# A change to a kernel

A Trainium2 kernel in Tile. Each change is traced through the code before it is run; then its result is given, and at the end why.

## The reference

~~~python
import math
import jax, jax.numpy as jnp
from jax import lax
import numpy as np
D_MODEL = 1024
BATCH = 1
SEQ = 2048
DEPTH = 1
HEAD_DIM = 64
CONV_WIDTH = D_MODEL // 2
CONV_GROUPS = CONV_WIDTH // HEAD_DIM
CONV_K = 3
LRU_WIDTH = D_MODEL
LRU_HEADS = LRU_WIDTH // HEAD_DIM
LRU_CONV_K = 4
LRU_C = 8.0
MIX_WIDTH = CONV_WIDTH + LRU_WIDTH
IN_COLS = 3 * CONV_WIDTH + 2 * LRU_WIDTH
D_FF = 4 * D_MODEL
EPS = 1e-6
kernel_name = "hymba_style_shortconv_rglru_block"
def rmsnorm(x, g):
    xf = x.astype(jnp.float32)
    y = xf * lax.rsqrt(jnp.mean(xf * xf, axis=-1, keepdims=True) + EPS)
    return (y * g.astype(jnp.float32)).astype(x.dtype)
def causal_dwconv(x, w):
    k_len = w.shape[0]
    s = x.shape[1]
    xp = jnp.pad(x, ((0, 0), (k_len - 1, 0), (0, 0)))
    y = w[0] * xp[:, 0:s]
    for k in range(1, k_len):
        y = y + w[k] * xp[:, k:k + s]
    return y
def block_diag_linear(x, w, b):
    bt, s, _ = x.shape
    xh = x.reshape(bt, s, LRU_HEADS, HEAD_DIM)
    y = jnp.einsum('bshi,hij->bshj', xh, w).reshape(bt, s, LRU_WIDTH)
    return y + b
def rg_lru(x, w_a, b_a, w_x, b_x, lam):
    r = jax.nn.sigmoid(block_diag_linear(x, w_a, b_a).astype(jnp.float32))
    i = jax.nn.sigmoid(block_diag_linear(x, w_x, b_x).astype(jnp.float32))
    log_a = -LRU_C * r * jax.nn.softplus(-lam.astype(jnp.float32))
    a = jnp.exp(log_a)
    mult = jnp.sqrt(-jnp.expm1(2.0 * log_a))
    bx = mult * (i * x.astype(jnp.float32))
    def combine(lhs, rhs):
        a1, b1 = lhs
        a2, b2 = rhs
        return a1 * a2, a2 * b1 + b2
    _, h = lax.associative_scan(combine, (a, bx), axis=1)
    return h.astype(x.dtype)
def setup_inputs(seed: int = 0) -> dict:
    key = jax.random.key(seed)
    ks = jax.random.split(key, 20)
    L = DEPTH
    nrm = jax.random.normal
    x = nrm(ks[0], (BATCH, SEQ, D_MODEL), jnp.float32)
    norm_mix_g = 1.0 + 0.02 * nrm(ks[1], (L, D_MODEL), jnp.float32)
    w_in = nrm(ks[2], (L, D_MODEL, IN_COLS), jnp.float32) * D_MODEL ** -0.5
    conv_w = nrm(ks[3], (L, CONV_K, CONV_WIDTH), jnp.float32) * CONV_K ** -0.5
    rnn_conv_w = nrm(ks[4], (L, LRU_CONV_K, LRU_WIDTH), jnp.float32) * LRU_CONV_K ** -0.5
    rnn_conv_b = 0.01 * nrm(ks[5], (L, LRU_WIDTH), jnp.float32)
    w_a = nrm(ks[6], (L, LRU_HEADS, HEAD_DIM, HEAD_DIM), jnp.float32) * HEAD_DIM ** -0.5
    b_a = 0.01 * nrm(ks[7], (L, LRU_WIDTH), jnp.float32)
    w_x = nrm(ks[8], (L, LRU_HEADS, HEAD_DIM, HEAD_DIM), jnp.float32) * HEAD_DIM ** -0.5
    b_x = 0.01 * nrm(ks[9], (L, LRU_WIDTH), jnp.float32)
    a_c = jax.random.uniform(ks[10], (L, LRU_WIDTH), jnp.float32, 0.9, 0.999)
    s = a_c ** (1.0 / LRU_C)
    lru_lambda = jnp.log(s) - jnp.log1p(-s)
    g_norm_conv = 1.0 + 0.02 * nrm(ks[11], (L, CONV_WIDTH), jnp.float32)
    g_norm_rnn = 1.0 + 0.02 * nrm(ks[12], (L, LRU_WIDTH), jnp.float32)
    w_out = nrm(ks[13], (L, MIX_WIDTH, D_MODEL), jnp.float32) * MIX_WIDTH ** -0.5
    norm_mlp_g = 1.0 + 0.02 * nrm(ks[14], (L, D_MODEL), jnp.float32)
    w_mlp_in = nrm(ks[15], (L, D_MODEL, D_FF), jnp.float32) * D_MODEL ** -0.5
    w_mlp_out = nrm(ks[16], (L, D_FF, D_MODEL), jnp.float32) * D_FF ** -0.5
    final_norm_g = 1.0 + 0.02 * nrm(ks[17], (D_MODEL,), jnp.float32)
    return {"x": x, "norm_mix_g": norm_mix_g, "w_in": w_in, "conv_w": conv_w,
            "rnn_conv_w": rnn_conv_w, "rnn_conv_b": rnn_conv_b,
            "w_a": w_a, "b_a": b_a, "w_x": w_x, "b_x": b_x,
            "lru_lambda": lru_lambda, "g_norm_conv": g_norm_conv,
            "g_norm_rnn": g_norm_rnn, "w_out": w_out, "norm_mlp_g": norm_mlp_g,
            "w_mlp_in": w_mlp_in, "w_mlp_out": w_mlp_out,
            "final_norm_g": final_norm_g}
def reference(x, norm_mix_g, w_in, conv_w, rnn_conv_w, rnn_conv_b, w_a, b_a,
              w_x, b_x, lru_lambda, g_norm_conv, g_norm_rnn, w_out,
              norm_mlp_g, w_mlp_in, w_mlp_out, final_norm_g):
    split_pts = [CONV_WIDTH, 2 * CONV_WIDTH, 3 * CONV_WIDTH,
                 3 * CONV_WIDTH + LRU_WIDTH]
    for l in range(DEPTH):
        h = rmsnorm(x, norm_mix_g[l])
        u = jnp.einsum('bsd,dc->bsc', h, w_in[l])
        gate_b, gate_c, v, x_r, g = jnp.split(u, split_pts, axis=-1)
        y_conv = gate_b * causal_dwconv(gate_c * v, conv_w[l])
        xr = causal_dwconv(x_r, rnn_conv_w[l]) + rnn_conv_b[l]
        y_rnn = rg_lru(xr, w_a[l], b_a[l], w_x[l], b_x[l], lru_lambda[l])
        y_rnn = y_rnn * jax.nn.gelu(g)
        y = jnp.concatenate([rmsnorm(y_conv, g_norm_conv[l]),
                             rmsnorm(y_rnn, g_norm_rnn[l])], axis=-1)
        x = x + jnp.einsum('bsc,cd->bsd', y, w_out[l])
        h = rmsnorm(x, norm_mlp_g[l])
        z = jnp.square(jax.nn.relu(jnp.einsum('bsd,df->bsf', h, w_mlp_in[l])))
        x = x + jnp.einsum('bsf,fd->bsd', z, w_mlp_out[l])
    return rmsnorm(x, final_norm_g)
_drawn_inputs = setup_inputs
def setup_inputs(seed=0):
    import zlib
    import numpy as np
    out = dict(_drawn_inputs(seed))
    spreads = {}
    factors = {'b_a': 28.086,
     'b_x': 21.869,
     'g_norm_conv': 82.129,
     'g_norm_rnn': 62.939,
     'norm_mlp_g': 13.776,
     'final_norm_g': 23.358}
    for name, (base, spread) in spreads.items():
        noise = np.random.default_rng([zlib.crc32(name.encode()), seed]).standard_normal(out[name].shape)
        drawn = base * np.exp(spread * noise) if base else spread * noise
        out[name] = __import__('jax').numpy.asarray(drawn.astype(out[name].dtype))
    for name, factor in factors.items():
        out[name] = (out[name] * factor).astype(out[name].dtype)
    return out
~~~

## The kernel

This version passes the check below. Parts that the changes do not touch are left out, as marked.

~~~python
from contextlib import ExitStack
import concourse.bass as bass
import concourse.tile as tile
from concourse import mybir
from concourse._compat import with_exitstack
from concourse.masks import make_identity
F32 = mybir.dt.float32
F32R = mybir.dt.float32r
AF = mybir.ActivationFunctionType
ALU = mybir.AluOpType
MUL, ADD, SUB, MAX = ALU.mult, ALU.add, ALU.subtract, ALU.max
P = 128
SEQ = 2048
D = 1024
KD = D // P
TB = 512
NB = SEQ // TB
NT = TB // P
NLRU = 8
NCONV = 4
COL_B, COL_C, COL_V, COL_X, COL_G = 0, 512, 1024, 1536, 2560
DFF = 4096
NS = DFF // 512
EPS = 1e-6
TSLOTS = 23
WSLOTS = 15
WARM = 6
AHEAD = 1
OUT_AHEAD = 2
# ... lines 30 to 33 left out
FETCHW = 4
LEADW = 2
ORDER = (1, 2, 6, 5, 7, 3, 4)
STEPS = {1: (0,), 2: (1,), 6: (2,), 5: (3,), 7: (4,)}
GROUPS = [("x%d" % p, COL_X + 256 * p, "g%d" % p, COL_G + 256 * p) for p in range(4)]
GROUPS += [("c%d" % p, COL_C + 256 * p, "v%d" % p, COL_V + 256 * p) for p in range(2)]
GROUPS += [("b0", COL_B, "b1", COL_B + 256)]
NG = len(GROUPS)
ROWS = [
# ... lines 43 to 67 left out
):
    nc = tc.nc
    V = nc.vector
# ... lines 71 to 73 left out
    w1 = w_mlp_in[0]
    w2 = w_mlp_out[0]
    outf = out[0]
    cp = ctx.enter_context(tc.tile_pool(name="cp", bufs=1))
    hp = ctx.enter_context(tc.tile_pool(name="hp", bufs=2))
    tp = ctx.enter_context(tc.tile_pool(name="tp", bufs=TSLOTS))
    wp = ctx.enter_context(tc.tile_pool(name="wp", bufs=WSLOTS))
    xp = ctx.enter_context(tc.tile_pool(name="xp", bufs=4))
    gp = ctx.enter_context(tc.tile_pool(name="gp", bufs=1))
    sp = ctx.enter_context(tc.tile_pool(name="sp", bufs=4))
    dp = ctx.enter_context(
        tc.tile_pool(name="dp", bufs=2, space=bass.MemoryType.DRAM)
    )
    psp = ctx.enter_context(
        tc.tile_pool(name="psp", bufs=4, space=bass.MemoryType.PSUM)
    )
    def temp(name, shape=(P, 2, TB), dt=F32):
        return tp.tile(list(shape), dt, tag="t", name=name)
    def wtile(name, shape=(P, 2, TB), dt=F32):
        return wp.tile(list(shape), dt, tag="w", name=name)
    def psum(name, shape=(P, 2, TB)):
        return psp.tile(list(shape), F32, tag="ps", name=name)
    def wide(name, extra=0):
        return xp.tile([P, 2, 2 * TB + extra], F32, tag="x", name=name)
    def duo(name, shape):
        t = xp.tile([P, 2] + list(shape[1:]), F32, tag="x", name=name)
        return [t[:, 0], t[:, 1]]
    def quad(name, shape, dt=F32):
        t = hp.tile([P, 4] + list(shape[1:]), dt, tag="h", name=name)
        return [t[:, n] for n in range(4)]
    def small(name):
        return sp.tile([P, NT], F32, tag=name, name=name)
    def load(dst, src):
        nc.sync.dma_start(dst, src)
    def spill(nm, t, queue=None):
        d = dp.tile(list(t.shape), F32, name="d_" + nm)
        (queue or nc.sync).dma_start(d, t)
        return d
    def spill_r(nm, t, queue):
        d = dp.tile(list(t.shape), F32, name="d_" + nm)
        queue.dma_start(d, t.bitcast(F32))
        return d
    def refill(nm, d, new=None):
        t = (new or temp)(nm, tuple(d.shape))
        nc.sync.dma_start(t, d)
        return t
    WSHAPE = (P, 4, 256)
    def halves(w, col):
        v = w[:, col : col + 256].rearrange("(k p) c -> p k c", p=P)
        return [v[:, 0:4, :], v[:, 4:8, :]]
    def rows_of(w, row):
        v = w[row : row + 256, :].rearrange("(j p) n -> p j n", p=P)
        return [v[:, 0:1, :], v[:, 1:2, :]]
# ... lines 127 to 140 left out
    def round_off(hi, src, lo):
        nc.scalar.copy(hi, src)
        latest[0] = V.tensor_tensor(lo, src, hi.bitcast(F32), SUB).ins
    latest = [None]
    def split_new(src, new, nm):
        shape = list(src.shape)
        hi = new(nm + "_hi", shape, F32R)
        lo = new(nm + "_lo", shape, F32R)
        round_off(hi, src, lo)
        return hi, lo
    def load_unit(u):
        if u < len(units) and u not in raws and u not in splits:
            nm, srcs, shape, _ = units[u]
            tiles = []
            for s in srcs:
                r = wtile("raw", shape)
                load(r, s)
                tiles.append(r)
            raws[u] = tiles
    def split_unit(u):
        if u >= len(units) or u in splits:
            return
        load_unit(u)
        rs = raws.pop(u)
        n = units[u][3]
        pairs = [split_new(r, wtile, "w") for r in rs]
# ... lines 167 to 172 left out
    def take(nm, ahead=AHEAD):
        u = cursor[0]
        assert units[u][0] == nm, (units[u][0], nm)
        cursor[0] += 1
        split_unit(u)
        for v in range(u + 1, u + ahead + 1):
            load_unit(v)
        if ahead:
            load_unit(u + ahead + 1)
        for v in range(u + 1, u + ahead + 1):
            split_unit(v)
        return splits.pop(u)
    def passes(s, m):
        return [(s[0], m[0]), (s[0], m[1]), (s[1], m[0])]
    def mm_cols(ps, w, h, j, ks):
        for k in ks:
            pl = passes(w, h(k))
            for i, (ws, hs) in enumerate(pl):
                nc.tensor.matmul(
                    ps[:, j, :],
                    ws[k // 4][:, k % 4, j * P : (j + 1) * P],
                    hs,
                    start=k == 0 and i == 0,
                    stop=k == KD - 1 and i == len(pl) - 1,
                )
    def col_products(nm, w, h):
        ps = psum("ps_" + nm[0])
        for ks in (range(4), range(4, KD)):
            for j in range(2):
                mm_cols(ps, w, h, j, ks)
        return ps
    def mm_rows(ps, y, w, j, t, first, final):
        pl = passes(y, w)
        for i, (ys, ws) in enumerate(pl):
            for half in range(2):
                nc.tensor.matmul(
                    ps[:, half, :],
                    ys[:, j, t * P : (t + 1) * P],
                    ws[j][:, 0, half * 512 : (half + 1) * 512],
                    start=first and i == 0,
                    stop=final and i == len(pl) - 1,
                )
    ident = cp.tile([P, P], F32, name="ident")
    make_identity(nc, ident)
    ones = cp.tile([P, P], F32, name="ones")
# ... lines 218 to 220 left out
    def x_rows(b, th, dh):
        r0 = b * TB + th * 256
        return x[r0 : r0 + 256, dh * 512 : dh * 512 + 512].rearrange(
            "(t p) d -> p t d", p=P
        )
    def load_x(b, ths=(0, 1)):
        for th in ths:
            for dh in range(2):
                xt[b, th, dh] = temp("x")
                load(xt[b, th, dh], x_rows(b, th, dh))
    def load_xt(b, qs=range(4)):
        for q in qs:
            xtt[b, q] = temp("xT")
            src = x_t[q * 256 : q * 256 + 256, b * TB : b * TB + TB]
            load(xtt[b, q], src.rearrange("(k p) s -> p k s", p=P))
    def load_xt_part(b, th):
        for q in range(2):
            r = temp("xT", (P, 4, 256))
            c0 = b * TB + th * 256
            src = x_t[q * 512 : q * 512 + 512, c0 : c0 + 256]
            xtt[b, q, th] = r
            load(r, src.rearrange("(k p) s -> p k s", p=P))
    def x_half(b, t, dh):
        return xt[b, t // 2, dh][:, t % 2, :]
    def gain(src):
        g = temp("gain", (P, D))
        load(g, src[None, :].broadcast_to([P, D]))
        return g
# ... lines 249 to 253 left out
    prm = cp.tile([P, o], F32, name="prm")
    def par(nm, i):
        return prm[:, off[nm] + i : off[nm] + i + 1]
# ... lines 257 to 263 left out
    warm = cp.tile([P, 1], F32, name="warm")
# ... lines 265 to 280 left out
    HALF = [slice(0, 512), slice(512, D)]
    def norm_tile(b, t, g):
# ... lines 283 to 293 left out
        return xs, root
    def squares(b, ts):
        s2 = [small("s2_%d" % i)[:, : len(ts)] for i in range(2)]
        for i in range(2):
            for k, t in enumerate(ts):
                xv = x_half(b, t, i)
                nc.scalar.activation(xv, xv, AF.Square, accum_out=s2[i][:, k : k + 1])
        return s2
    def norm_rows(s2, n, rs=None):
        if rs is None:
            rs = small("rs_x")[:, :n]
        V.tensor_add(s2[0], s2[0], s2[1])
        rstd_of(rs, s2[0], n)
        return rs
    def diagonal(rs, n):
        diag = temp("diag", (P, n, P))
        for k in range(n):
            V.tensor_scalar(diag[:, k, :], ident, rs[:, k : k + 1], None, MUL)
        return diag
    def spread(rs, n, diag=None):
        if diag is None:
            diag = diagonal(rs, n)
        ps = psum("bc", (P, n * P))
        nc.tensor.matmul(ps, ones, diag.rearrange("p n q -> p (n q)"), start=True, stop=True)
        return ps
    def scale_rows(r, k0, bc, n):
        for k in range(n):
            V.scalar_tensor_tensor(r[:, k, :], r[:, k, :], par("norm_mix_g", k0 + k), bc, MUL, MUL)
# ... lines 322 to 324 left out
    ):
        h0 = (
            hp.tile([P, KD, TB], F32R, tag="h", name="h_hi"),
            hp.tile([P, KD, TB], F32R, tag="h", name="h_lo"),
# ... lines 329 to 336 left out
        def first(th, q, ns=range(3)):
            for n in ns:
                a, b = ((0, 0), (0, 1), (1, 0))[n]
                for j in range(2):
                    for k in range(4):
                        nc.tensor.matmul(
                            start_x[:, j, 256 * th : 256 * th + 256],
                            w_first[a][q][:, k, j * P : (j + 1) * P],
                            h0[b][:, 4 * q + k, 256 * th : 256 * th + 256],
                            start=q == 0 and n == 0 and k == 0,
                            stop=q == 1 and n == 2 and k == 3,
                        )
# ... lines 349 to 369 left out
    l_neg = cp.tile(L8, F32, name="l_neg")
    l_abs = cp.tile(L8, F32, name="l_abs")
    l_u = cp.tile(L8, F32, name="l_u")
    l_d = cp.tile(L8, F32, name="l_d")
    l_w = cp.tile(L8, F32, name="l_w")
    l_w2 = cp.tile(L8, F32, name="l_w2")
    l_s = cp.tile(L8, F32, name="l_s")
    sp4 = cp.tile(L8, F32, name="sp4")
    sp8 = cp.tile(L8, F32, name="sp8")
# ... lines 379 to 393 left out
    halo = cp.tile([P, NLRU, 3], F32, name="halo")
    haloc = cp.tile([P, NCONV, 2], F32, name="haloc")
    state = cp.tile([P, NLRU, 1], F32, name="state")
    rs_next = cp.tile([P, 2, NT], F32, name="rs_next")
# ... lines 398 to 401 left out
        def __init__(self, b, rs):
            self.b = b
            self.rs = rs
            self.s2 = [small("s2_%d" % i) for i in range(2)]
        def part(self, n):
            th, dh = n // 2, n % 2
            r = temp("xq")
            load(r, x_rows(self.b, th, dh))
            for k in range(2):
                c = 2 * th + k
                nc.scalar.activation(
                    r[:, k], r[:, k], AF.Square, accum_out=self.s2[dh][:, c : c + 1]
                )
        def factors(self):
            norm_rows(self.s2, NT, self.rs)
        def spread(self, bc):
            nc.scalar.copy(bc, spread(self.rs, NT))
    class Lru:
        def __init__(self, c, new=temp):
            self.c = c
            self.j = c % 2
            self.new = new
# ... lines 424 to 472 left out
        def out(self, g, acc):
            V.tensor_mul(self.y, self.v, g[:, self.j, :])
            acc = add_sq(acc, self.y, self.v)
            return spill("y", self.y, nc.scalar), acc
    def add_sq(acc, y, q):
        nc.scalar.activation(q, y, AF.Square)
        if acc is None:
            return q
        V.tensor_add(acc, acc, q)
        return acc
    def load_gate(pr):
        raw = gp.tile([P, 2, 2, P], F32, name="gate_raw")
        nc.gpsimd.dma_start(raw, gate_w[:, 2 * pr : 2 * pr + 2])
        t = temp("gate", (P, 2, 2, 2, P), F32R)
        s = (t[:, 0], t[:, 1])
        round_off(s[0], raw, s[1])
        return s
    def new_xin(pr):
        xin = wide("xr_in", 3)
        nc.scalar.copy(xin[:, :, 0:3], halo[:, 2 * pr : 2 * pr + 2, :])
        return xin
    def keep_halo(pr, xin):
        nc.gpsimd.tensor_copy(halo[:, 2 * pr : 2 * pr + 2, :], xin[:, :, 2 * TB : 2 * TB + 3])
    def block(t, blk, at=0):
        return t[:, :, at + blk * TB : at + blk * TB + TB]
    def new_cv(pr):
        cv = wide("cv", 2)
        nc.scalar.copy(cv[:, :, 0:2], haloc[:, 2 * pr : 2 * pr + 2, :])
        return cv
# ... lines 502 to 518 left out
    def conv_out(u, acc):
        for j in range(2):
            acc = add_sq(acc, u[:, j, :], temp("q", (P, 2 * TB)))
        return acc
# ... lines 523 to 537 left out
    def split_y(y, nm, c0):
        hi = temp("y_hi", dt=F32R)
        lo = temp("y_lo", dt=F32R)
        for j in range(2):
            g = par(nm, c0 + j)
            nc.scalar.activation(hi[:, j, :], y[:, j, :], AF.Copy, scale=g)
            V.scalar_tensor_tensor(
                lo[:, j, :], y[:, j, :], g, hi[:, j, :].bitcast(F32), MUL, SUB
            )
        return (hi, lo)
    def fetch_y(ys, pr, blk):
        y = temp("y")
        for j in range(2):
            load(y[:, j, :], ys[2 * pr + j][:, blk * TB : blk * TB + TB])
        return y
    def weight_sums(a11, a12, a21, a22, tt=None):
        tt = V.tensor_tensor
        tt(a11, a11, a21, SUB)
        tt(a21, a21, a22, ADD)
        tt(a22, a22, a11, SUB)
        tt(a12, a12, a22, SUB)
        return {7: a11, 5: a21, 6: a22, 3: a12}
    def keep_sums(n):
        for i, t in weight_sums(*rawkept.pop(n)).items():
            kept[n, i] = spill("wk", t)
    def mixers_plain(h):
# ... lines 564 to 567 left out
        def both(nm, drain, blks=range(2), w=None):
            w = w or take(nm)
            for blk in blks:
                drain(blk, col_products(nm, w, h[blk]))
            return w
# ... lines 573 to 576 left out
            def drain_x(blk, ps):
                nc.scalar.copy(block(xin, blk, 3), ps)
            def drain_g(blk, ps):
                nc.scalar.activation(block(g, blk), ps, AF.Gelu_apprx_tanh)
# ... lines 581 to 641 left out
    class In:
        def __init__(self, n):
            self.n = n
            self.raw = {}
            self.ready = {}
        def fetch(self, i):
            ds = kept.pop((self.n, i))
            if i in (1, 2, 4):
                self.ready[i] = [wtile("wr", WSHAPE, F32R) for _ in range(2)]
                for t, d in zip(self.ready[i], ds):
                    nc.gpsimd.dma_start(t, d)
            else:
                self.raw[i] = refill("wk", ds, wtile)
        def prepare(self, i):
            if i in self.raw:
                self.ready[i] = split_new(self.raw.pop(i), wtile, "w")
        def multiply(self, i, H):
            block_product(self, self.ready.pop(i), i, H, "in")
    def block_product(s, w, i, H, nm):
        if i in (1, 2, 5):
# ... lines 662 to 682 left out
                        skip_group_check=i not in (1, 2, 5),
                    )
    class InLru(In):
        def drain(self, i):
            add = V.tensor_add
            if i == 1:
                self.xin = new_xin(self.n)
                nc.scalar.copy(block(self.xin, 0, 3), self.x)
            elif i == 2:
                add(block(self.xin, 0, 3), self.y, block(self.xin, 0, 3))
            elif i == 6:
                nc.scalar.copy(block(self.xin, 1, 3), self.x)
            elif i == 5:
                self.g = wide("g")
                nc.scalar.copy(block(self.g, 1), self.w)
            elif i == 7:
                add(block(self.g, 1), self.x, block(self.g, 1))
            elif i == 3:
                add(block(self.xin, 1, 3), self.w, block(self.xin, 1, 3))
                self.units = [Lru(2 * self.n + k, wtile) for k in range(2)]
                self.units[0].conv(self.xin)
                self.gw = load_gate(self.n)
            elif i == 4:
                nc.scalar.activation(block(self.g, 0), self.x, AF.Gelu_apprx_tanh)
                nc.scalar.activation(block(self.g, 1), block(self.g, 1), AF.Gelu_apprx_tanh)
    class InConv(In):
        def drain(self, i):
            add = V.tensor_add
            if i == 1:
                self.c = wide("gc")
                nc.scalar.copy(block(self.c, 0), self.x)
            elif i == 2:
                add(block(self.c, 0), self.y, block(self.c, 0))
            elif i == 6:
                nc.scalar.copy(block(self.c, 1), self.x)
            elif i == 5:
                self.cv = new_cv(self.n - 4)
                nc.scalar.copy(block(self.cv, 1, 2), self.w)
            elif i == 7:
                add(block(self.cv, 1, 2), self.x, block(self.cv, 1, 2))
            elif i == 3:
                add(block(self.c, 1), self.w, block(self.c, 1))
                V.tensor_mul(block(self.cv, 1, 2), block(self.cv, 1, 2), block(self.c, 1))
            elif i == 4:
                V.tensor_mul(block(self.cv, 0, 2), self.x, block(self.c, 0))
                self.u = conv_short(self.n - 4, self.cv)
    class InGate(In):
        def drain(self, i):
            def gated(u, blk, a):
                V.tensor_mul(block(u, blk), a, block(u, blk))
            def snap(ps):
                t = temp("snap")
                nc.scalar.copy(t, ps)
                return t
            def plus(t, ps):
                V.tensor_add(t, ps, t)
                return t
            u = self.us
            if i == 1:
                self.t0 = snap(self.x)
            elif i == 2:
                gated(u[0], 0, plus(self.t0, self.y))
            elif i == 6:
                self.t1 = snap(self.x)
            elif i == 5:
                self.t2 = snap(self.w)
            elif i == 7:
                gated(u[1], 1, plus(self.t2, self.x))
            elif i == 3:
                gated(u[0], 1, plus(self.t1, self.w))
            elif i == 4:
                gated(u[1], 0, self.x)
    def mixers_blocks(H, more):
        G = [InLru(n) for n in range(4)] + [InConv(n) for n in (4, 5)] + [InGate(6)]
        seq = [(n, i) for n in range(2) for i in ORDER[:2]]
        seq += [(n, i) for n in range(2) for i in ORDER[2:]]
        seq += [(n, i) for n in range(2, NG) for i in ORDER]
        acc = None
        accA = None
        ysB = []
        for n in range(-FETCHW, len(seq)):
            for m, sums in ((n + FETCHW, True), (n + FETCHW - 1, False)):
                if 0 <= m < len(seq) and (seq[m][1] not in (1, 2, 4)) == sums:
                    G[seq[m][0]].fetch(seq[m][1])
            m = n + LEADW
            if 0 <= m < len(seq):
                G[seq[m][0]].prepare(seq[m][1])
            if n < 0:
                continue
            s, i = seq[n]
            if s == 6 and i == 1:
                G[6].us = [G[4].u, G[5].u]
            G[s].multiply(i, H)
            G[s].drain(i)
            more(n)
            if 1 <= s <= 4:
                p = G[s - 1]
                for step in ({6: (0,), 5: (1, 2), 7: (3, 4)} if s == 1 else STEPS).get(i, ()):
                    if step == 0:
                        p.units[0].gate(p.gw)
                        p.units[1].conv(p.xin)
                    elif step == 1:
                        p.units[0].scan()
                    elif step == 2:
                        p.units[1].gate(p.gw)
                        y, acc = p.units[0].out(p.g, acc)
                        ysB.append(y)
                    elif step == 3:
                        p.units[1].scan()
                    else:
                        y, acc = p.units[1].out(p.g, acc)
                        ysB.append(y)
            if s == 6 and i == 6:
                rB = stats(acc, D, "B")
                fetched = [fetch_y(ysB, pr, 0) for pr in range(2)]
            if s == 6 and i == 7:
                early = split_y(fetched[0], "g_norm_rnn", 0)
            if s == 6 and i == 3:
                accA = conv_out(G[4].u, accA)
        accA = conv_out(G[5].u, accA)
        return G[6].us, ysB, accA, rB, fetched, early
    class Up:
        def __init__(self, s):
            self.s = s
            self.ready = {}
            self.out = {}
        def load(self, fs=range(2)):
            v = w1[:, 512 * self.s : 512 * self.s + 512].rearrange(
                "(h k p) (f c) -> f h p k c", p=P, h=2, f=2
            )
            for f in fs:
                pair = duo("w1", WSHAPE)
                for h in range(2):
                    load(pair[h], v[f, h])
                if f == 0:
                    self.a11, self.a12 = pair
                else:
                    self.a21, self.a22 = pair
        def sums(self, i):
            tt = V.tensor_tensor
            if i == 6:
                self.s3 = wtile("s3", WSHAPE)
                tt(self.s3, self.a11, self.a21, SUB)
                tt(self.a21, self.a21, self.a22, ADD)
                self.s2 = self.a11
                tt(self.s2, self.a21, self.a11, SUB)
            if i == 3:
                tt(self.a12, self.a12, self.s2, SUB)
        def prepare(self, i):
            src = {1: "a11", 2: "a12", 6: "s2", 5: "a21", 7: "s3", 3: "a12", 4: "a22"}[i]
            self.ready[i] = split_new(getattr(self, src), wtile, "w")
        def multiply(self, i, H):
            block_product(self, self.ready.pop(i), i, H, "up")
        def drain(self, i, Z):
            def snap(ps):
                t = wtile("snap")
                nc.scalar.copy(t, ps)
                return t
            def square(t):
                V.scalar_tensor_tensor(t, t, 0.0, t, MAX, MUL)
            def keep(nm, t):
                Z[self.s, nm] = spill("z", t)
            tt = V.tensor_tensor
            if i == 1:
                self.c11 = snap(self.x)
            elif i == 2:
                V.tensor_add(self.c11, self.y, self.c11)
                square(self.c11)
                keep(1, self.c11)
            elif i == 6:
                self.c12 = snap(self.x)
            elif i == 5:
                self.c22 = snap(self.w)
            elif i == 7:
                V.tensor_add(self.c22, self.x, self.c22)
                square(self.c22)
                keep(4, self.c22)
            elif i == 3:
                V.tensor_add(self.c12, self.w, self.c12)
                square(self.c12)
                s3 = temp("z3")
                tt(s3, self.c11, self.c12, SUB)
                keep(7, s3)
                tt(self.c12, self.c12, self.c22, ADD)
                keep(5, self.c12)
                self.z2 = temp("z2")
                tt(self.z2, self.c12, self.c11, SUB)
                keep(6, self.z2)
            elif i == 4:
                c21 = wtile("snap")
                nc.scalar.activation(c21, self.x, AF.Relu)
                nc.scalar.activation(c21, c21, AF.Square)
                keep(2, c21)
                z4 = temp("z4")
                tt(z4, c21, self.z2, SUB)
                keep(3, z4)
    def w2_quarters(a):
        v = w2[512 * a : 512 * a + 512, :].rearrange("(f j p) (e n) -> f e p j n", p=P, f=2, e=2)
        return {11: v[0, 0], 21: v[1, 0], 12: v[0, 1], 22: v[1, 1]}
    W2 = {}
    def w2_sums(job):
        a, p = job // 2, job % 2
        v = w2[512 * a : 512 * a + 512, :].rearrange("(f j p) n -> j p f n", p=P, f=2)[p]
        ts = duo("w2", (P, D))
        tt = V.tensor_tensor
        b11, b21, b12, b22 = (t[:, e * TB : e * TB + TB] for e in range(2) for t in ts)
        for f in range(2):
            nc.gpsimd.dma_start(ts[f], v[:, f])
        tt(b22, b22, b12, SUB)
        tt(b12, b12, b11, SUB)
        tt(b11, b11, b22, ADD)
        tt(b21, b21, b11, SUB)
        for i, t in ((7, b22), (5, b12), (6, b11), (4, b21)):
            if p == 0:
                W2[a, i] = dp.tile([P, 2, TB], F32, name="d_w2")
            nc.gpsimd.dma_start(W2[a, i][:, p], t)
    class Down:
        def __init__(self, b):
            self.b = b
            self.z = {}
            self.w = {}
            self.ready = {}
        def fetch(self, i, a, Z):
            self.z[i, a] = refill("z", Z[a, i])
            if a % 2 == 0:
                self.w[i, a], self.w[i, a + 1] = duo("w2", (P, 2, TB))
            t = self.w[i, a]
            if i in (1, 2, 3):
                load(t, w2_quarters(a)[{1: 11, 2: 21, 3: 22}[i]])
            else:
                load(t, W2[a, i])
        def prepare(self, i, a):
            self.ready[i, a] = (
                split_new(self.z.pop((i, a)), wtile, "z"),
                split_new(self.w.pop((i, a)), wtile, "w"),
            )
        def multiply(self, i, a, ts=range(NT)):
            z, w = self.ready[i, a]
            if a == 0 and i in (1, 2, 5):
                ps = [psum("dn") for _ in range(2)]
                if i == 1:
                    self.x = ps
                elif i == 2:
                    self.y = ps
                else:
                    self.v = ps
            ps = {2: "y", 5: "v", 3: "v"}.get(i, "x")
            ps = getattr(self, ps)
            pl = passes(z, w)
            for t in ts:
                for p in range(2):
                    for n, (zs, ws) in enumerate(pl):
                        nc.tensor.matmul(
                            ps[t // 2][:, t % 2, :],
                            zs[:, p, t * P : (t + 1) * P],
                            ws[:, p, :],
                            start=i in (1, 2, 5) and a == 0 and p == 0 and n == 0,
                            stop=a == NS - 1 and p == 1 and n == len(pl) - 1,
                            skip_group_check=i not in (1, 2, 5),
                        )
        def drain(self, i):
            b = self.b
            def add(b, dh, ps):
                for th in range(2):
                    V.tensor_add(xt[b, th, dh], ps[th], xt[b, th, dh])
            if i == 1:
                add(b, 0, self.x)
            elif i == 2:
                add(b, 0, self.y)
            elif i == 6:
                add(b, 1, self.x)
            elif i == 5:
                add(b + 1, 1, self.v)
            elif i == 7:
                add(b + 1, 1, self.x)
            elif i == 3:
                add(b, 1, self.v)
            elif i == 4:
                add(b + 1, 0, self.x)
    def finish_squares(b, t, ss, dhs):
        for i in dhs:
            sq = temp("sq", (P, TB))
            nc.scalar.activation(sq, x_half(b, t, i), AF.Square, accum_out=ss[:, i : i + 1])
    def finish_tile(b, t, gfin, ss=None, queues=None):
        rs = small("rs")[:, 0:1]
        if ss is None:
            ss = small("ss")
            finish_squares(b, t, ss, range(2))
        else:
            finish_squares(b, t, ss, (0,))
        V.tensor_add(ss[:, 0:1], ss[:, 0:1], ss[:, 1:2])
        rstd_of(rs, ss[:, 0:1], 1)
        r0 = b * TB + t * P
        for i, sl in enumerate(HALF):
            xv = x_half(b, t, i)
            V.scalar_tensor_tensor(xv, xv, rs, gfin[:, sl], MUL, MUL)
            (queues or (nc.gpsimd, nc.gpsimd))[i].dma_start(outf[r0 : r0 + P, sl], xv)
    def finish(b):
        gfin = gain(final_norm_g)
        for t in range(NT):
            finish_tile(b, t, gfin)
    def w_out_rows(b, ysB, rB, ys, during, early):
        blk = b % 2
        po = [psum("po") for _ in range(NT)]
        for pr in range(4):
            w = take("oB%d" % pr, ahead=OUT_AHEAD)
            if pr < 2:
                ys.append(fetch_y(ysB, pr + 2, blk))
            y = early if pr == 0 else split_y(ys[pr], "g_norm_rnn", 2 * pr)
            during(pr)
            for t in range(NT):
                for j in range(2):
                    mm_rows(po[t], y, w, j, t, pr == 0 and j == 0, pr == 3 and j == 1)
        for t in range(NT):
            for dh in range(2):
                xv = x_half(b, t, dh)
                V.scalar_tensor_tensor(xv, po[t][:, dh], rB[blk][:, t : t + 1], xv, MUL, ADD)
    def turn(xs, t, r):
        ps = psum("tps", (P, KD, P))
        for k in range(KD):
            nc.tensor.transpose(ps[:, k, :], xs[:, k // 4, k % 4 * P : (k % 4 + 1) * P], ident)
        for q in range(4):
            nc.scalar.copy(r[q][:, :, t * P : (t + 1) * P], ps[:, 2 * q : 2 * q + 2, :])
    def split_conv(us, blk):
        return [split_y(block(us[pr], blk), "g_norm_conv", 2 * pr) for pr in range(2)]
    def w_out_conv(b, ys, rA, ahead, after):
        blk = b % 2
        gmlp = gain(norm_mlp_g[0])
        ws = [take("oA0", ahead=ahead), take("oA1", ahead=0)]
        xs = []
        for t in range(NT):
            po = psum("po")
            for pr in range(2):
                for j in range(2):
                    mm_rows(po, ys[pr], ws[pr], j, t, pr == 0 and j == 0, pr == 1 and j == 1)
            for dh in range(2):
                xv = x_half(b, t, dh)
                V.scalar_tensor_tensor(xv, po[:, dh], rA[blk][:, t : t + 1], xv, MUL, ADD)
            x_n, root = norm_tile(b, t, gmlp)
            xs.append(x_n)
            if t % 2:
                for dh in range(2):
                    keep_x[b, t // 2, dh] = spill("x2", xt[b, t // 2, dh], nc.gpsimd)
            if t > 1:
                with tc.issue_after(root):
                    after(t - 2, xs[t - 2])
        return xs[2:]
    class Operands:
        def __init__(self):
            self.H = {}
        def set(self, i, hi, lo):
            self.H[i] = (hi, lo)
        def first_two(self, i, src):
            if i not in self.H:
                w = hp.tile([P, 2, 4, TB], F32R, tag="h", name="H%d" % i)
                self.w = w
                self.set(i, lambda k: w[:, 0, k], lambda k: w[:, 1, k])
                self.q = 0
            q = self.q
            ks = slice(2 * q, 2 * q + 2)
            round_off(self.w[:, 0, ks], src, self.w[:, 1, ks])
            self.q += 1
        def begin(self, i):
            hl = [[temp("H%d" % i, dt=F32R) for _ in range(2)] for _ in range(2)]
            self.set(
                i,
                lambda k: hl[0][k // 2][:, k % 2, :],
                lambda k: hl[1][k // 2][:, k % 2, :],
            )
            return hl
        def put(self, hl, src, sl=slice(None)):
            for q in range(2):
                round_off(hl[0][q][:, :, sl], src[q][:, :, sl], hl[1][q][:, :, sl])
    def prepare_second():
        rows = Rows(1, small("rs_x"))
        for n in range(4):
            rows.part(n)
        load_xt(1)
        rows.factors()
        bc = temp("bcs", (P, TB))
        rows.spread(bc)
        his, los = [], []
        for q in range(4):
            r = xtt[1, q]
            scale_rows(r, 2 * q, bc, 2)
            hi, lo = split_new(r, temp, "h1")
            his.append(hi)
            los.append(lo)
        h[1] = lambda k: (his[k // 2][:, k % 2, :], los[k // 2][:, k % 2, :])
    h = [lambda k: (h0[0][:, k, :], h0[1][:, k, :]), None]
    keep_x = {}
    for b in range(0, NB, 2):
        more = b + 2 < NB
        if b == 0:
            us, ysB, accA, rB, fetched, early = mixers_plain(h)
        else:
            with tc.manual_schedule(engines={nc.tensor.engine}):
                us, ysB, accA, rB, fetched, early = mixers_blocks(ops.H, finish_operands)
        load_x(b)
        raw0 = [temp("raw0") for _ in range(4)]
        w_out_rows(b, ysB, rB, fetched, lambda pr: None, early)
        rA = stats(accA, 512, "A")
        load_x(b + 1)
        fetched = [fetch_y(ysB, pr, 1) for pr in range(2)]
        early = split_y(fetched[0], "g_norm_rnn", 0)
        xs = w_out_conv(b, split_conv(us, 0), rA, 2, lambda t, xs: turn(xs, t, raw0))
        ysA = split_conv(us, 1)
        ups = [Up(s) for s in range(NS)]
        ops = Operands()
        def during(pr):
            if pr < 2:
                turn(xs[pr], 2 + pr, raw0)
            else:
                for q in range(2):
                    ops.first_two(pr - 1, raw0[2 * pr - 4 + q])
            if pr == 3:
                ups[0].load((0,))
        w_out_rows(b + 1, ysB, rB, fetched, during, early)
        raw1 = [temp("raw1") for _ in range(4)]
        t2 = [wtile("T2") for _ in range(2)]
        his = {}
        def rest(t, xs):
            turn(xs, t, raw1)
            sl = slice(t * P, (t + 1) * P)
            for q in range(2):
                t1 = raw0[q][:, :, sl]
                V.tensor_tensor(t1, raw1[q][:, :, sl], t1, SUB)
                V.tensor_tensor(t2[q][:, :, sl], raw1[2 + q][:, :, sl], t1, SUB)
                V.tensor_tensor(raw0[2 + q][:, :, sl], raw0[2 + q][:, :, sl], t2[q][:, :, sl], SUB)
            if t == 0:
                his[6], his[5] = ops.begin(6), ops.begin(5)
            ops.put(his[6], t2, sl)
            ops.put(his[5], raw0[:2], sl)
        with tc.manual_schedule(engines={nc.tensor.engine}):
            Z = {}
            seq = [(s, i) for s in range(3) for i in ORDER[:2]]
            seq += [(s, i) for s in range(3) for i in ORDER[2:]]
            seq += [(s, i) for s in range(3, NS) for i in ORDER]
            down = Down(b)
            jobs = list(range(2 * NS))
            dseq = [(i, a) for i in ORDER for a in range(NS)]
            for n in range(-LEAD1, len(seq)):
                if n == 0:
                    xs = w_out_conv(b + 1, ysA, rA, 1, rest)
                m = n + LEAD1
                if m < len(seq):
                    s, i = seq[m]
                    ups[s].prepare(i)
                    if i in (3, 4):
                        if s == 0:
                            ups[i - 2].load((1,))
                        elif not more and s + 2 < NS:
                            ups[s + 2].load((i - 3,))
                        elif more and s == 1 and i == 3:
                            ups[3].load((0,))
                        elif more and s > 1 and s + i - 2 < NS:
                            ups[s + i - 2].load((4 - i,))
                m = n + SUMS1
                if 0 <= m < len(seq):
                    ups[seq[m][0]].sums(seq[m][1])
                if n == -LEAD1:
                    ups[1].load((0,))
                    ups[2].load((0,))
                    ups[0].load((1,))
                if n < 0:
                    continue
                s, i = seq[n]
                ups[s].multiply(i, ops.H)
                ups[s].drain(i, Z)
                if more and s > 1 and i in (1, 6, 7) and n > 12 and jobs:
                    w2_sums(jobs.pop(0))
                if n == 0:
                    rest(2, xs[0])
                if n == 1:
                    rest(3, xs[1])
                if n == 2:
                    for q in range(2):
                        V.tensor_tensor(raw1[q], raw1[2 + q], raw1[q], SUB)
                    ops.put(ops.begin(7), raw1[:2])
                if n == 3:
                    ops.put(ops.begin(3), raw1[2:])
                if n == 4:
                    ops.put(ops.begin(4), raw0[2:])
                if s == NS - 1 and i in (5, 7, 3, 4):
                    m = (5, 7, 3, 4).index(i)
                    if m < FETCH2:
                        down.fetch(*dseq[m], Z)
                    if i in (3, 4):
                        down.prepare(*dseq[i - 3])
            R = None
            for n in range(len(dseq) - (0 if more else 2)):
                m = n + LEAD2
                if 1 < m < len(dseq):
                    down.prepare(*dseq[m])
                m = n + FETCH2
                if m < len(dseq):
                    down.fetch(*dseq[m], Z)
                i, a = dseq[n]
                down.multiply(i, a)
                if a == NS - 1:
                    down.drain(i)
                if a == 2 and i in (1, 6, 5, 4):
                    bb, dh = {1: (b, 0), 6: (b, 1), 5: (b + 1, 1), 4: (b + 1, 0)}[i]
                    for th in range(2):
                        xt[bb, th, dh] = refill("x2", keep_x[bb, th, dh])
                if (i, a) == (4, 0):
                    finish(b)
                if more:
                    if (i, a) == (5, 0):
                        load_xt(2)
                        ops2 = Operands()
                    if (i, a) == (6, 1):
                        diags = [diagonal(rs_next[:, k, :], NT) for k in range(2)]
                    if (i, a) == (6, 4):
                        bcs = [temp("bcs", (P, TB)) for _ in range(2)]
                        for k in range(2):
                            nc.scalar.copy(bcs[k], spread(rs_next[:, k, :], NT, diags[k]))
                    if i == 7 and a < 4:
                        r0 = [xtt[2, q] for q in range(4)]
                        scale_rows(r0[a], 2 * a, bcs[0], 2)
                        ops2.first_two(1 + a // 2, r0[a])
                    if (i, a) == (7, 4):
                        load_xt(3)
                    if i == 3 and a < 4:
                        r1 = [xtt[3, q] for q in range(4)]
                        scale_rows(r1[a], 2 * a, bcs[1], 2)
                    if i == 3 and a in (5, 6):
                        q = a - 5
                        V.tensor_tensor(r0[q], r1[q], r0[q], SUB)
                    if i == 4 and a in (0, 1):
                        if a == 0:
                            T2 = [temp("T2") for _ in range(2)]
                        V.tensor_tensor(T2[a], r1[2 + a], r0[a], SUB)
                        V.tensor_tensor(r0[2 + a], r0[2 + a], T2[a], SUB)
                        V.tensor_tensor(r1[a], r1[2 + a], r1[a], SUB)
                    if i == 4 and a == 3:
                        ops2.put(ops2.begin(6), T2)
                    if i == 4 and a == 5:
                        ops2.put(ops2.begin(5), r0[:2])
            if not more:
                gfin = gain(final_norm_g)
                ends = [small("ss") for _ in range(NT)]
                for t in range(NT):
                    finish_squares(b + 1, t, ends[t], (1,))
                for t in range(NT):
                    for i, a in dseq[-2:]:
                        down.multiply(i, a, (t,))
                    xv = x_half(b + 1, t, 0)
                    V.tensor_add(xv, down.x[t // 2][:, t % 2], xv)
                    finish_tile(b + 1, t, gfin, ends[t], (nc.sync, nc.scalar))
        if more:
            finish(b + 1)
            ops = ops2
            def finish_operands(n):
                if n == 0:
                    ops.put(ops.begin(7), r1[:2])
                if n == 1:
                    ops.put(ops.begin(3), r1[2:])
                if n == 2:
                    ops.put(ops.begin(4), r0[2:])
_INS = ["x", "norm_mix_g", "w_in", "conv_w", "rnn_conv_w", "rnn_conv_b", "w_a", "b_a",
        "w_x", "b_x", "lru_lambda", "g_norm_conv", "g_norm_rnn", "w_out", "norm_mlp_g",
        "w_mlp_in", "w_mlp_out", "final_norm_g"]
_ARGS = ["x", "w_in", "w_out", "norm_mlp_g", "w_mlp_in", "w_mlp_out", "final_norm_g",
         "x_t", "params", "gate_w"]
_OUTS = [((1, 2048, 1024), "float32")]
def _lay_out(inputs):
    import numpy as _np
    a = {n: _np.asarray(inputs[n]) for n in _INS}
    a["x_t"] = a["x"][0].T
    a["params"] = _np.concatenate([a[n].reshape(-1, P) for n, _ in ROWS]).T
    g = _np.zeros((P, NLRU, 2, P), _np.float32)
    for n, nm in enumerate(("w_a", "w_x")):
        w = a[nm][0].reshape(NLRU, 2, 64, 64)
        for e in range(2):
            s = slice(64 * e, 64 * e + 64)
            g[s, :, n, s] = w[:, e].transpose(1, 0, 2)
    a["gate_w"] = g
    return a
def kernel(**inputs):
    import numpy as _np
    import concourse.bacc as _bacc
    import concourse.tile as _tile
    from concourse import mybir as _mybir
    from concourse.bass_utils import run_bass_kernel_spmd as _run
    nc = _bacc.Bacc("TRN2", target_bir_lowering=False, num_devices=1, dynamic_dma_scratch_size=2048)
    laid = _lay_out(inputs)
    arrays, args = {}, []
    for name in _ARGS:
        a = _np.ascontiguousarray(laid[name])
        arrays[f"in_{name}_dram"] = a
        args.append(nc.dram_tensor(f"in_{name}_dram", a.shape, _mybir.dt.from_np(a.dtype), kind="ExternalInput").ap())
    for i, (shape, dtype) in enumerate(_OUTS):
        dt = _mybir.dt.from_np(_np.dtype(dtype))
        args.append(nc.dram_tensor(f"out_{i}_dram", shape, dt, kind="ExternalOutput").ap())
    with _tile.TileContext(nc) as tc:
        block_kernel(tc, *args)
    r = _run(nc, [arrays], core_ids=[0])
    return r.results[0]["out_0_dram"]
~~~

## The check

Each version is built for the chip and then run in the instruction-level simulator with its race detector on. The run must end, and the outputs must be finite and agree with the reference within bounds. A version can fail by a data race, a semaphore race, a deadlock, NaN or inf, wrong values, a read of memory that it has not written, or a refusal by the build. The simulator fills memory that was never written with NaN and refuses most reads of bytes that still belong to an earlier tile. Tile gives a tile its slot at its first write; tiles of one tag take their slots in the order in which the code first writes them, while other ready work may be reordered; a deadlock over slots is found when the kernel is built.

## Change 1, to the kernel above

~~~diff
--- before.py
+++ after.py
@@ -880,10 +880,9 @@
         v = w2[512 * a : 512 * a + 512, :].rearrange("(f j p) (e n) -> f e p j n", p=P, f=2, e=2)
         return {11: v[0, 0], 21: v[1, 0], 12: v[0, 1], 22: v[1, 1]}
     W2 = {}
-    def w2_sums(job):
+    def w2_sums(job, ts):
         a, p = job // 2, job % 2
         v = w2[512 * a : 512 * a + 512, :].rearrange("(f j p) n -> j p f n", p=P, f=2)[p]
-        ts = duo("w2", (P, D))
         tt = V.tensor_tensor
         b11, b21, b12, b22 = (t[:, e * TB : e * TB + TB] for e in range(2) for t in ts)
         for f in range(2):
@@ -1149,8 +1148,8 @@
                 s, i = seq[n]
                 ups[s].multiply(i, ops.H)
                 ups[s].drain(i, Z)
-                if more and s > 1 and i in (1, 6, 7) and n > 12 and jobs:
-                    w2_sums(jobs.pop(0))
+                if more and ((s, i) == (1, 4) or s > 1 and n > 12 and i in (1, 5)):
+                    w2_sums(jobs.pop(0), duo("w2", (P, D)))
                 if n == 0:
                     rest(2, xs[0])
                 if n == 1:
@@ -1188,6 +1187,10 @@
                 if (i, a) == (4, 0):
                     finish(b)
                 if more:
+                    if n in (3, 6):
+                        ts = quad("w2", (P, D))
+                        for k in (0, 2):
+                            w2_sums(jobs.pop(0), ts[k : k + 2])
                     if (i, a) == (5, 0):
                         load_xt(2)
                         ops2 = Operands()
~~~

### Trace

1. Hunks in order.
   - Hunk 1: `w2_sums(job, ts)` receives its two [P, D] views instead of calling `duo("w2", (P, D))`.
   - Hunk 2: the Up loop now calls it at `(s, i) == (1, 4)` and at i in (1, 5) for s > 1, n > 12. The views come from tag "x" (4 slots), and the `and jobs` guard is gone.
   - Hunk 3: the Down loop, at n = 3 and 6 when `more`, takes `quad("w2", (P, D))` from tag "h" (2 slots) and runs two jobs on it.

2. Job count. `jobs` holds 2*NS = 16. `seq` has the first two products of s = 0..2 at n = 0..5, the rest of s = 0, 1, 2 at 6..10, 11..15, 16..20, and s = 3..7 at 21..55. The new condition fires at n = 15 for (1,4) and n = 17 for (2,5). (2,1) sits at n = 4 and is excluded by `n > 12`. For s = 3..7 it fires twice each: 10. That makes 12 jobs. The Down loop pops 2 at n = 3 and 2 at n = 6, so exactly 16 pops. `and` binds tighter than `or`, and `more` covers both arms, so b = 2 pops nothing. No pop meets an empty list.

3. Is every `W2[a, i]` created before `fetch` reads it? Jobs 12, 13 (a = 6, p = 0, 1) run at Down n = 3, and 14, 15 (a = 7) at n = 6. The first fetches are (6, 6) at dseq index 22 and (6, 7) at 23, issued at n = index - FETCH2. FETCH2 is left out, but the Up loop prefetches only m = 0..3 and the Down loop begins at m = FETCH2. `self.z.pop((i, a))` would otherwise miss an entry, so FETCH2 is at most 4. The fetches fall at n >= 18 and n >= 19. Both p halves are written before then in code, and the DRAM tile read depends on those writes through Tile. b = 2 reads the same complete dictionary.

4. Views and bytes of `quad`. `hp.tile([P, 4, 1024])` in F32 is 16384 bytes per partition. `h_hi` is [P, 8, 512] at 4 bytes, also 16384, so the slot does not grow. `ts[k : k + 2]` with k = 0, 2 gives two [P, 1024] views. `v[:, f]` is [128, 1024], matching. Each DMA fills all 1024 columns before the subtractions read `b11..b22`, so no old or unwritten byte is read. The comprehension order e outer, f inner still gives b11 = ts[0] left, b21 = ts[1] left, b12 and b22 right. Names `ts` and `k` at the outer level disturb neither n, i nor a.

5. Does tag "h" deadlock? Write order at b = 0 is h0 pair, H1, H2, quad at n = 3, quad at n = 6, then H1, H2 of `ops2`. The old H1, H2 are operands of Up products; which products is in the left-out part of `block_product`, but at b = 0 `ops.H` is passed only in the Up loop, all of it before Down on the tensor engine. So quad 1 and quad 2 get their slots from finished matmuls. Each quad is freed after its VectorE sums and its gpsimd DMAs to `W2`, which wait on nothing later. `ops2.first_two` first writes at i = 7, n = 32 and n = 34, after both quads in code. No cycle appears.

6. Tag "x" in Up, 4 slots. Early: U0f0, U1f0, U2f0, U0f1 fill it. At m = 9 and 10, U1f1 and U2f1 follow the last reads of U0f0 and U0f1. At m = 14, U3f0 replaces U1f0. Held: U3f0, U2f0, U1f1, U2f1. Would the new earlier job at n = 15 find a slot? `ups[s].prepare(i)` for (1,4) is at m = 15, that is n = 15 - LEAD1, coded no later than the job in that iteration. It ends U1f1's last read, so one slot opens.

7. Middle trip, s = 3: (2,3) and (2,4) load U3f1 and U4f0 after the prepares that free U2f0 and U2f1. Three pairs stay held and one slot cycles through jobs; (3,1) and (3,5) use it in turn. Last trip, s = 7: U7f0, U7f1, the job at (7,5), and the first `down.fetch` duo make four. Down then adds no jobs to "x". Jobs depend only on their own load, sums and stores, so a queued pair waits but always proceeds.

8. Ordering and engine legality. All sums are `V.tensor_tensor` on full F32 SBUF operands starting at partition 0, so no quadrant mismatch arises. In-place updates are on identical views. The DMAs stay on gpsimd; the Trainium skill says two DMAs on one queue are not ordered with each other, so correctness rests on Tile's dependencies from tile accesses, which cover load to sum, sum to store, and store to refill. Formulas are untouched, hence so are the values.

9. Weighing: no fault found. The riskiest new access is the quad in the slots of H1 and H2, closed by those tiles being read only through `ups[s].multiply(i, ops.H)` before Down and rewritten only from n = 32 on. The forecast is that the version passes, the remaining doubt resting on scheduler behaviour over slots.

Verdict before the run: it passes the check (chance of passing: 90 in 100).

### Result

The version passed the check.

## Why change 1 passed

A near version produced NaN or inf:

~~~text
NonfiniteError: d_w2_6324 has 65536 nan elements, 50%
~~~

From that version to this one:

~~~diff
--- before.py
+++ after.py
@@ -1149,5 +1149,5 @@
                 ups[s].multiply(i, ops.H)
                 ups[s].drain(i, Z)
-                if more and s > 1 and i in (1, 5) and n > 12 and jobs:
+                if more and ((s, i) == (1, 4) or s > 1 and n > 12 and i in (1, 5)):
                     w2_sums(jobs.pop(0), duo("w2", (P, D)))
                 if n == 0:
@@ -1188,5 +1188,5 @@
                     finish(b)
                 if more:
-                    if n in (3, 6) and jobs:
+                    if n in (3, 6):
                         ts = quad("w2", (P, D))
                         for k in (0, 2):
~~~

The weak point is the job count. `jobs = list(range(2 * NS))` holds 16 entries, and each call of `w2_sums` writes only one half, `W2[a, i][:, p]`, of a DRAM tile that `Down.fetch` later reads whole. The code's rule is that exactly 16 calls must run.

The Up loop now fires at (1, 4), n = 15, at (2, 5), n = 17, and twice for each s = 3..7: 12 jobs. The Down loop takes two at n = 3 and two at n = 6, so all 16 are done. The arm `(s, i) == (1, 4)` supplies the twelfth.

The near version had only `s > 1 and i in (1, 5) and n > 12`, hence 11 Up jobs. Its Down loop took jobs 11 to 14, and job 15 (a = 7, p = 1) never ran. The tiles `W2[7, i]` were allocated by job 14 with p = 0, but their p = 1 half stayed unwritten. Such a tile has 128 * 2 * 512 = 131072 elements; half is 65536, the message's count and its 50%. The message names a `d_w2` tile but not its i; it is likely one of the four with a = 7.

The trace in hindsight. The forecast was right. Step 2 decided it: 12 jobs from the Up loop plus 4 from the Down loop against 16 entries, recounted and correct. Step 3 closed the other side, both p halves being written before the (6, 6) and (6, 7) fetches at dseq indices 22 and 23. Step 9 named the `quad` slots in tag "h" as the riskiest access; the near run broke on the job count instead, which step 2 had already closed. Step 5 rested partly on the left-out `block_product`, and step 6 on the left-out LEAD1. The pass settles the doubts over slots in tags "h" and "x" for this build; it settles nothing about a chip.

To carry over. When a change moves the places that pop a work list, count the pops over the whole loop nest against the list's length, and check that every part of each tile read whole has a job that writes it. A list left non-empty raises no error by itself.
